# A change to a kernel

A Trainium2 kernel in Tile. Each change is traced through the code before it is run; then its result is given, and at the end why.

## The inputs

From the reference program:

~~~python
D_MODEL = 1024
BATCH = 1
SEQ = 1024
DEPTH = 1
N_MIXERS = 2
EPS = 1e-6
GDN_QK_HEADS = 8
GDN_V_HEADS = 16
GDN_HEAD_DIM = 128
GDN_CONV = 4
GDN_CHUNK = 64
GDN_QK_W = GDN_QK_HEADS * GDN_HEAD_DIM
GDN_V_W = GDN_V_HEADS * GDN_HEAD_DIM
GDN_CONV_W = 2 * GDN_QK_W + GDN_V_W
GDN_IN = GDN_CONV_W + GDN_V_W + 2 * GDN_V_HEADS
NSA_HEADS = 16
NSA_GROUPS = 4
NSA_HPG = NSA_HEADS // NSA_GROUPS
NSA_HEAD_DIM = 64
NSA_CMP_LEN = 32
NSA_CMP_STRIDE = 16
NSA_SLC_LEN = 64
NSA_TOP_K = 8
NSA_WINDOW = 512
NSA_QBLOCK = 128
NSA_Q_W = NSA_HEADS * NSA_HEAD_DIM
NSA_KV_W = NSA_GROUPS * NSA_HEAD_DIM
NSA_IN = 2 * NSA_Q_W + 6 * NSA_KV_W + 3 * NSA_HEADS
REL_BUCKETS = 32
REL_MAX_DIST = 128
NEG_INF = -1e30
kernel_name = 'hybrid_gdn_nsa_adaln'
_drawn_inputs = setup_inputs
def setup_inputs(seed: int = 0) -> dict:
    key = jax.random.key(seed)
    ks = jax.random.split(key, 20)
    n_a = (DEPTH + N_MIXERS - 1) // N_MIXERS
    n_b = DEPTH // N_MIXERS
    nrm = lambda k, shape, scale: jax.random.normal(k, shape, jnp.float32) * scale
    dt = jnp.exp(jax.random.uniform(ks[7], (n_a, GDN_V_HEADS), jnp.float32, math.log(1e-3), math.log(1e-1)))
    return {
        'x': nrm(ks[0], (BATCH, SEQ, D_MODEL), 1.0),
        'c': nrm(ks[1], (BATCH, D_MODEL), 1.0),
        'ada_w': nrm(ks[2], (DEPTH, D_MODEL, 3 * D_MODEL), D_MODEL ** -0.5),
        'ada_b': nrm(ks[3], (DEPTH, 3 * D_MODEL), 0.01),
        'norm_g': 1.0 + nrm(ks[4], (DEPTH, D_MODEL), 0.05),
        'gdn_w_in': nrm(ks[5], (n_a, D_MODEL, GDN_IN), D_MODEL ** -0.5),
        'gdn_conv_w': nrm(ks[6], (n_a, GDN_CONV, GDN_CONV_W), GDN_CONV ** -0.5),
        'gdn_a_log': jnp.log(jax.random.uniform(ks[8], (n_a, GDN_V_HEADS), jnp.float32, 1.0, 16.0)),
        'gdn_dt_bias': dt + jnp.log(-jnp.expm1(-dt)),
        'gdn_norm_w': 1.0 + nrm(ks[9], (n_a, GDN_HEAD_DIM), 0.05),
        'gdn_w_out': nrm(ks[10], (n_a, GDN_V_W, D_MODEL), GDN_V_W ** -0.5),
        'nsa_w_in': nrm(ks[11], (n_b, D_MODEL, NSA_IN), D_MODEL ** -0.5),
        'nsa_cmp_pos': nrm(ks[12], (n_b, 2, NSA_CMP_LEN, NSA_HEAD_DIM), 0.1),
        'nsa_cmp_w1': nrm(ks[13], (n_b, 2, NSA_CMP_LEN * NSA_HEAD_DIM, NSA_HEAD_DIM), (NSA_CMP_LEN * NSA_HEAD_DIM) ** -0.5),
        'nsa_cmp_w2': nrm(ks[14], (n_b, 2, NSA_HEAD_DIM, NSA_HEAD_DIM), NSA_HEAD_DIM ** -0.5),
        'nsa_w_out': nrm(ks[15], (n_b, NSA_Q_W, D_MODEL), NSA_Q_W ** -0.5),
        'rel_bias': nrm(ks[16], (REL_BUCKETS, NSA_HEADS), 0.5),
        'final_g': 1.0 + nrm(ks[17], (D_MODEL,), 0.05),
    }
def setup_inputs(seed=0):
    import zlib
    import numpy as np
    out = dict(_drawn_inputs(seed))
    spreads = {}
    factors = {'ada_b': 5.087}
    for name, (base, spread) in spreads.items():
        noise = np.random.default_rng([zlib.crc32(name.encode()), seed]).standard_normal(out[name].shape)
        drawn = base * np.exp(spread * noise) if base else spread * noise
        out[name] = jnp.asarray(drawn.astype(out[name].dtype))
    for name, factor in factors.items():
        out[name] = (out[name] * factor).astype(out[name].dtype)
    return out
~~~

## The kernel

This version passes the check below. Parts that the changes do not touch are left out, as marked.

~~~python
import itertools
from contextlib import ExitStack
import concourse.bass as bass
import concourse.tile as tile
from concourse import mybir
from concourse._compat import with_exitstack
from concourse.masks import make_identity
F32 = mybir.dt.float32
F32R = mybir.dt.float32r
BF16 = mybir.dt.bfloat16
AF = mybir.ActivationFunctionType
ALU = mybir.AluOpType
PSUM = bass.MemoryType.PSUM
DRAM = bass.MemoryType.DRAM
P = 128
EPS = 1e-6
NEG = -1e30
XB, WB = 8, 3
WA0 = 7
EV_ACT = (0, 1, 3, 5)
KV = (0, 0, 6, 6, 6, 6, 6, 7)
WARM = 14
PRE = (3, 5)
ND, ND0 = 3, 2
ZQ = (3, 2, 2, 2, 2, 2, 2, 1, 0)
RG = 1
LAG, ZB, WGB, OB = 3, 5, 2, 3
EARLY, NLAST = 4, 3
NE = 15
# ... lines 30 to 44 stand in the diff
            if a.end is None:
                return None
            t = max(t, a.end + (LATS if a.eng == self.eng else LAT))
# ... lines 48 to 59 stand in the diff
        return op
    def mark(self):
        op = Op()
        op.end = self.now
        return op
    def hold(self, tag, readers):
        ops = []
        self.held.setdefault(tag, []).append((ops, readers))
        return ops
    def avail(self, tag, bufs):
        left = [(o, n) for o, n in self.held.get(tag, []) if len(o) < n or any(not self.done(a) for a in o)]
        self.held[tag] = left
        return len(left) < bufs
    def done(self, *ops):
        return all(o is None or (o.end is not None and o.end + LATP <= self.now) for o in ops)
    def advance(self, upto):
        while True:
            best = None
            for eng, q in self.queue.items():
                if not q:
                    continue
                free = self.free.get(eng, 0)
                ready = [(max(t, free), op) for op in q[:80] if (t := op.start()) is not None]
# ... lines 83 to 86 left out
                if best is None or t < best[0]:
                    best = (t, eng, op)
            if best is None or best[0] > upto:
                return
            t, eng, op = best
            self.queue[eng].remove(op)
            op.fn()
            if op.table and op.table != self.table:
                t, self.table = t + TABLE, op.table
            op.end = t + op.cost
            if eng in self.free:
                self.free[eng] = op.end
    def flush(self):
        while any(self.queue.values()):
            self.now += 1000
            self.advance(self.now)
@with_exitstack
def gdn_layer(ctx: ExitStack, tc: tile.TileContext, x, c, ada_w, ada_b, norm_g, w_in, conv_w, a_log, dt_bias,
              norm_w, w_out, final_g, out):
    nc = tc.nc
    B, T, D = x.shape
    KT = D // P
    NT = T // P
    HQ = 8
    HV = 16
    NTAP = conv_w.shape[1]
    TH = 512
    NHALF = T // TH
    NCT = 32
    Z0 = NCT * P
# ... lines 117 to 120 left out
    const = ctx.enter_context(tc.tile_pool(name="const", bufs=1))
    wpool = ctx.enter_context(tc.tile_pool(name="wpool", bufs=2))
# ... lines 123 to 133 left out
    nc.gpsimd.affine_select(triu, ones, pattern=[[1, P]], compare_op=ALU.is_ge, fill=0.0, base=0,
                            channel_multiplier=-1)
    mask = const.tile([P, P], F32, name="mask")
# ... lines 137 to 142 left out
    GS = [P, NT, HV]
    beta = const.tile(GS, F32, name="beta")
    ngc = const.tile(GS, F32, name="ngc")
# ... lines 146 to 153 left out
    def h_part(hf, part, dtype=F32R):
        name = f"h{hf}{part}"
        return hpool.tile([P, 4, TH], dtype, name=name, tag=name, bufs=1)
# ... lines 157 to 159 left out
        nc.gpsimd.tensor_tensor(lo, raw, hi.bitcast(F32), op=ALU.subtract)
    wv = w_in.rearrange("(k p) n -> p k n", p=P)
    ahead = {}
    def load_w(c0, m, pool, hi_tag="whi", lo_tag="wlo", bufs=2):
        if c0 in ahead:
            return ahead.pop(c0)
        hi = pool.tile([P, KT, P], F32R, name=hi_tag, tag=hi_tag, bufs=bufs)
        lo = pool.tile([P, KT, P], F32R, name=lo_tag, tag=lo_tag, bufs=bufs)
        for k4 in range(0, KT, 4):
            ks = slice(k4, k4 + 4)
            raw = wpool.tile([P, 4, P], F32, name="wraw", tag="wraw", bufs=3)
# ... lines 171 to 173 left out
    def project_k(w, m, half, ps, k):
        hi, lo = w
# ... lines 176 to 182 left out
        return pp.tile(list(shape), F32, name=tag, tag=tag, bufs=nbuf.get(tag, 1))
    p0 = ExitStack()
    q0 = p0.enter_context(tc.tile_pool(name="q0", bufs=1))
    rows = q0.tile([41, P], F32, name="rows")
# ... lines 187 to 235 left out
    def ada_slice(wa, accs, ks=range(KT), k0=0):
# ... lines 237 to 254 left out
    def modulate(i):
# ... lines 256 to 267 left out
        for hf in range(NHALF):
            s = slice(hf * TH, (hf + 1) * TH)
            nc.scalar.activation(xT[:, i, s], xT[:, i, s], AF.Identity, scale=scale_c[:, i:i + 1],
                                 bias=shift_c[:, i:i + 1])
# ... lines 272 to 279 left out
        for hf in range(NHALF):
# ... lines 281 to 285 left out
    def gates(ptb, held):
# ... lines 287 to 292 left out
        V = lambda fn, *after, cost=330: order.put("dve", cost, fn, after, rank=0)
        A = lambda fn, *after: order.put("act", 350, fn, after, table="exp")
        order.put("pool", 300, lambda: nc.gpsimd.tensor_tensor(below, ones, triu, op=ALU.subtract))
        h0 = order.put("act", 300, lambda: nc.scalar.copy(pba, ptb[:, :, 3 * HV:]), holds=held)
        h1 = order.put("act", 300, lambda: nc.scalar.copy(pbb, ptb[:, :, 2 * HV:3 * HV]), holds=held)
        h0 = V(lambda: nc.vector.tensor_tensor(pba, pba, ptb[:, :, HV:2 * HV], op=ALU.add), h0)
# ... lines 299 to 325 left out
        order.gc = order.put("sp", DMA, lambda: nc.sync.dma_start(out=gc_dram.rearrange("h n c -> (h n) c"), in_=grow),
                             (a,))
# ... lines 328 to 332 left out
        order.gate = (d, e, f, b)
# ... lines 334 to 340 left out
    def first_w(j, load=False):
        c0, m = first[j]
        if load:
            raw = q0.tile([P, D], F32, name="w0raw", tag="xt", bufs=XB)[:, :KT * m].rearrange("p (k n) -> p k n", n=m)
# ... lines 345 to 350 left out
    def first_lo(j):
        hi, lo = w0[j][:, :, 0], w0[j][:, :, 1]
        nc.vector.tensor_tensor(lo, raw0[j], hi.bitcast(F32), op=ALU.subtract)
# ... lines 354 to 364 left out
    with tc.manual_schedule(engines={nc.tensor.engine, nc.vector.engine, nc.scalar.engine, nc.gpsimd.engine}):
# ... lines 366 to 400 left out
        for i in range(KT):
# ... lines 402 to 410 left out
            for hf in range(NHALF):
                first_project(i, 2, hf)
            units += [(i, j, hf) for hf in range(NHALF) for j in range(2)]
            if i == 0:
# ... lines 415 to 417 left out
                nc.scalar.activation(nea, nea, AF.Exp)
            if i in PRE:
                c0 = (9, 1)[PRE.index(i)] * P
                ahead[c0] = load_w(c0, P, wpool)
# ... lines 422 to 425 left out
    cp = ctx.enter_context(tc.tile_pool(name="cp", bufs=2))
# ... lines 427 to 431 left out
    order = Order()
    order.table = "exp"
    act, vec, pool = (lambda fn, n, *after, **kw: order.put("act", AC.get(n, n), fn, after, **kw),
                      lambda fn, n, *after, **kw: order.put("dve", VC.get(n, n), fn, after, **kw),
                      lambda fn, n, *after, **kw: order.put("pool", n, fn, after, **kw))
    load = lambda fn, *after, **kw: order.put("sp", DMA, fn, after, **kw)
    done, free = order.done, lambda tag: order.avail(tag, nbuf.get(tag, 1))
    rings = {}
    def ring(tag, bufs):
        r = rings.setdefault(tag, [])
        r.append([])
        return (r[-bufs - 1] if len(r) > bufs else []), r[-1]
# ... lines 444 to 461 stand in the diff
                                                                     op1=ALU.add), 512, *d)]
            mine += d
            self.prev = xb, a
            return act(lambda: nc.scalar.activation(dst, dst, AF.Silu), 512, *d, table="silu")
    def new_kq():
        return [cp.tile([P, 2, TH], F32, name="kq", tag="kq", bufs=4) for _ in range(NHALF)]
    wq, wready = [], {}
    def loader():
        while True:
            yield lambda: bool(wq) and order.avail("w", 2)
            c0 = wq.pop(0)
            held = order.hold("w", 1)
            if c0 in ahead:
                wready[c0] = ahead.pop(c0), (), held
                continue
            hi = wpool.tile([P, KT, P], F32R, name="whi", tag="whi", bufs=2)
            lo = wpool.tile([P, KT, P], F32R, name="wlo", tag="wlo", bufs=2)
            ops = []
            for k4 in range(0, KT, 4):
                yield lambda: order.avail("wraw", 3)
                raw = wpool.tile([P, 4, P], F32, name="wraw", tag="wraw", bufs=3)
                r = order.hold("wraw", 1)
                ks = slice(k4, k4 + 4)
                d = load(lambda raw=raw, ks=ks, c0=c0: nc.sync.dma_start(out=raw, in_=wv[:, ks, c0:c0 + P]))
                a = act(lambda raw=raw, ks=ks, hi=hi: nc.scalar.copy(hi[:, ks], raw), 512, d, rank=2)
                ops.append(vec(lambda raw=raw, ks=ks, hi=hi, lo=lo: nc.vector.tensor_tensor(
                    lo[:, ks], raw, hi[:, ks].bitcast(F32), op=ALU.subtract), 720, a, rank=2, holds=r))
            wready[c0] = (hi, lo), ops, held
    def project(c0, half, last):
        yield lambda: c0 in wready and done(*wready[c0][1]) and free("pj")
        (hi, lo), _, held = wready[c0]
        ps, ph = bank("pj"), order.hold("pj", 1 if c0 >= Z0 else 2)
        for k in range(KT):
            for n, (a, b) in enumerate(((hi, h_hi), (hi, h_lo), (lo, h_hi))):
                nc.tensor.matmul(ps, lhsT=a[:, k], rhs=b[half][k // 4][:, k % 4], start=(k == 0 and n == 0),
                                 stop=(k == KT - 1 and n == 2))
                order.now += MM
                if k < KT - 1 or n < 2:
                    yield None
        if last:
            held.append(order.mark())
        return ps, ph
    def trans(readers):
        return bank("tr", (P, 4, P)), order.hold("tr", readers)
    class Group:
        def __init__(self, gi):
            self.kq, self.kqop = None, [[None, None] for _ in range(NHALF)]
            self.gated = [0, 0]
            self.passed = [Op() for _ in range(NHALF)]
            self.vop, self.ats, self.inverted = {}, None, [False, False]
            self.nop, self.TTop, self.normed, self.left = [], {}, False, None
        def gone(self):
            return self.left is not None and all(o.end is not None for o in self.left)
    def proj_kq(gi, G):
        G.kq = []
        old = Gs[gi - 2] if gi > 1 else None
        for j, ct in ((0, 8 + gi), (1, gi)):
            cv = Conv(ct)
            for hf in range(NHALF):
                if j == 0:
                    yield lambda: not old or done(old.passed[hf])
                    G.kq.append(cp.tile([P, 2, TH], F32, name="kq", tag="kq", bufs=4))
                ps, ph = yield from project(ct * P, hf, hf == NHALF - 1)
                G.kqop[hf][j] = cv(ps, ph, G.kq[hf][:, j], [old.passed[hf]] if old else [])
                yield None
    def norms(gi, G):
        G.em, G.ktok, G.rinv, G.oeps, G.brk, G.bkd, G.TT = [], [], [], [], [], [], []
        h0 = 2 * gi
        yield lambda: hasattr(order, "gate") and done(*order.gate, order.gc) and (gi < 2 or Gs[gi - 2].gone())
        em = cp.tile([P, 2, NT, P], F32, name="em", tag="em", bufs=2)
        d = load(lambda: nc.sync.dma_start(
# ... lines 533 to 543 stand in the diff
        G.normed = True
    def half_norms(h0, G, em, hf):
        n0 = 4 * hf
        ssk = cp.tile([P, 4], F32, name="ssk", tag="ssk")
        ssq = cp.tile([P, 4], F32, name="ssq", tag="ssq")
        ktok = cp.tile([P, 4, P], F32, name="ktok", tag="ktok", bufs=4)
        yield lambda: G.kqop[hf][0] and done(G.kqop[hf][0]) and free("tr")
        pk, held = trans(5)
        for j in range(4):
            nc.tensor.transpose(pk[:, j], G.kq[hf][:, 0, j * P:(j + 1) * P], ident)
        order.now += TP
        kt = act(lambda: nc.scalar.copy(ktok, pk), 512, holds=held)
        k = [act(lambda j=j: nc.scalar.activation(pk[:, j], pk[:, j], AF.Square, accum_out=ssk[:, j:j + 1]), 282,
                 kt, holds=held) for j in range(4)]
        yield lambda: G.kqop[hf][1] and done(G.kqop[hf][1]) and free("tr")
        pq, held = trans(4)
        for j in range(4):
            nc.tensor.transpose(pq[:, j], G.kq[hf][:, 1, j * P:(j + 1) * P], ident)
        order.now += TP
        q = [act(lambda j=j: nc.scalar.activation(pq[:, j], pq[:, j], AF.Square, accum_out=ssq[:, j:j + 1]), 282,
                 holds=held) for j in range(4)]
# ... lines 565 to 568 left out
        d = vec(lambda: nc.vector.tensor_scalar_add(ssk, ssk, EPS), 150, *k)
        r = pool(lambda: nc.gpsimd.tensor_tensor(rinv, ssk, pos_half[:, :4], op=ALU.pow), 1000, d)
        d = vec(lambda: nc.vector.reciprocal(ssk, ssk), 180, r)
        o = vec(lambda: nc.vector.tensor_scalar(oeps, ssq, EPS, EPS * P, op0=ALU.add, op1=ALU.mult), 150, *q)
        b = vec(lambda n0=n0: nc.vector.tensor_tensor(
            brk, beta[:, n0:n0 + 4, h0:h0 + 2], ssk[:, :, None].to_broadcast([P, 4, 2]), op=ALU.mult), 170, d)
        f = vec(lambda n0=n0: nc.vector.tensor_tensor(bkd, brk, kdec[:, n0:n0 + 4, h0:h0 + 2], op=ALU.mult), 170, b)
        G.nop.append((kt, r, o, b, f))
        for have, new in ((G.em, em[:, :, n0:n0 + 4]), (G.ktok, ktok), (G.rinv, rinv), (G.oeps, oeps), (G.brk, brk),
                          (G.bkd, bkd)):
            have.append(new)
    def stage_a(gi, G):
        yield lambda: G.nop
        kq, ats, old = G.kq, [], Gs[gi - 1] if gi else None
        D1 = dram.tile([16, P, 32], F32, name="D1", tag="D1", bufs=2)
        D2 = dram.tile([16, 4, 16, 2, 32], F32, name="D2", tag="D2", bufs=2)
        G.emop2, st1 = [], []
        for hf in range(NHALF):
            yield lambda: len(G.nop) > hf
            em, brk = G.em[hf], G.brk[hf]
            at, ops = None, []
            for j in range(4):
# ... lines 591 to 596 left out
                a = [vec(lambda h=h, j=j, pg2=pg2, at=at, em=em, brk=brk: nc.vector.scalar_tensor_tensor(
                    at[:, 2 * j + h], pg2[:, 0], brk[:, j, h:h + 1], em[:, h, j], op0=ALU.mult, op1=ALU.mult), 128,
                         holds=held) for h in range(2)]
# ... lines 600 to 626 left out
        G.d2 = [load(lambda p=p: nc.sync.dma_start(out=D2[:, :, :, p, :].rearrange("u b m i -> (u b) m i"),
                                                   in_=tb[64 * p:64 * p + 64]), *d) for p in range(2)]
        G.ats, G.D2, G.inverted = ats, D2, [False, False]
        yield from levels(gi, G, 0)
        yield from levels(gi, G, 1)
    def levels(gi, G, hf):
# ... lines 633 to 646 left out
        pa, held = trans(2)
# ... lines 648 to 653 left out
        order.now += 700
        pn = cp.tile([P, 8, 32], F32, name="pn", tag="pn2", bufs=1)
        n = [act(lambda: nc.scalar.mul(pn[32:64], pa[32:64, :, :32], -1.0), 370, rank=0, holds=held),
             vec(lambda: nc.vector.tensor_scalar_mul(pn[96:128], pa[96:128, :, :32], -1.0), 430, rank=0, holds=held)]
        yield lambda: done(*n) and free("tr")
        px, held = trans(3)
# ... lines 660 to 664 left out
        order.now += 700
        x = [vec(lambda: nc.vector.transpose(TE[32:64, :, 0:32], px[0:32, :, :32]), 440, rank=0, holds=held)]
        x += [vec(lambda: nc.vector.tensor_copy(tt[0:32, :, 32:64], px[0:32, :, :32]), 400, x[0], rank=0, holds=held),
              vec(lambda: nc.vector.tensor_copy(tt[64:96, :, 96:128], px[64:96, :, :32]), 400, x[0], rank=0, holds=held)]
        yield lambda: done(x[0]) and free("tr")
        pb, held = trans(1)
# ... lines 671 to 673 left out
        order.now += 800
        pn2 = cp.tile([P, 8, 64], F32, name="pn2", tag="pn2", bufs=1)
        m = act(lambda: nc.scalar.mul(pn2[64:128], pb[64:128], -1.0), 590, rank=0, holds=held)
        yield lambda: done(m, *x) and free("tr")
        pc, held = trans(1)
# ... lines 679 to 681 left out
        order.now += 800
        G.TTop[hf] = vec(lambda: nc.vector.tensor_copy(tt[0:64, :, 64:128], pc[0:64]), 620, rank=0, holds=held)
        G.inverted[hf] = True
        yield None
    def values(gi, G, more):
        G.vtok = []
        def turn(vT, h, hf, over):
            pv, held = trans(1)
            for j in range(4):
                nc.tensor.transpose(pv[:, j], vT[:, j * P:(j + 1) * P], ident)
            order.now += TP
            over.end = order.now
            G.vop[hf, h] = vec(lambda: nc.vector.tensor_tensor(
# ... lines 695 to 704 stand in the diff
                    ps, ph = yield from project(ct * P, hf, hf == NHALF - 1)
                    yield lambda: len(waiting) < VB
                    vT = cp.tile([P, TH], F32, name="vT", tag="vT", bufs=VB)
                    old, mine = ring("vT", VB)
# ... lines 709 to 714 stand in the diff
        waiting = []
        source = itertools.chain(tiles(), more or [])
        end = object()
        y = next(source, end)
        while y is not end:
            if ready():
                turn(*waiting.pop(0)[1:])
                yield None
            elif y is None:
                yield None
                y = next(source, end)
            else:
                yield lambda: y() or ready()
                if y():
                    y = next(source, end)
# ... lines 730 to 733 left out
    def out_gate(head, G):
        for hf in range(NHALF):
            ps, ph = yield from project(Z0 + head * P, hf, hf == NHALF - 1)
            yield lambda: order.avail("sz", 2)
            sz, held = cp.tile([P, TH], F32, name="sz", tag="sz"), order.hold("sz", 1)
            def store(hf=hf, sz=sz):
                nc.sync.dma_start(out=z_dram[head, :, hf * TH:(hf + 1) * TH], in_=sz)
                G.gated[hf] += 1
            load(store, act(lambda ps=ps, sz=sz: nc.scalar.activation(sz, ps, AF.Silu), 512, rank=0, table="silu",
                            holds=ph), holds=held)
            yield None
    late, zs = [], {}
    def fetch():
        for G, gi, n, *_ in late:
            if (gi, n) not in zs and len(zs) < ZB and G.gated[n // 4] == 2:
                z = cp.tile([P, 2, P], F32, name="z", tag="z", bufs=ZB)
                zs[gi, n] = z, load(lambda z=z, n=n, h=2 * gi: nc.sync.dma_start(
                    out=z, in_=z_dram[h:h + 2, :, n * P:(n + 1) * P].rearrange("h e t -> e h t")))
    def finish():
        G, gi, n, o, op = late.pop(0)
        pot, held = bank("pot", (P, 2, P)), order.hold("pot", 1)
        for h in range(2):
            nc.tensor.transpose(pot[:, h], o[:, h], ident)
        order.now += M2
        oT, stored = cp.tile([P, 2, P], F32, name="oT", tag="oT", bufs=OB), order.hold("oT", 1)
        z, zo = zs.pop((gi, n))
        a = act(lambda: nc.scalar.mul(oT, pot, normw_c), 470, holds=held)
# ... lines 761 to 770 left out
    def scan(gi, G):
        h0 = 2 * gi
# ... lines 773 to 793 left out
        for n in range(NT):
# ... lines 795 to 802 left out
            if n > 0:
                nc.tensor.matmul(pks[:, 0], lhsT=kq[:, 0, js], rhs=st, start=True, stop=True)
                order.now += M4
                r = cp.tile([P, 2, P], F32, name="r", tag="r", bufs=1)
                ro = [vec(lambda h=h, n=n, pks=pks, r=r, vtok=vtok, j=j: nc.vector.scalar_tensor_tensor(
                    r[:, h], pks[:, 0, h], negc[:, n, h0 + h:h0 + h + 1], vtok[:, j, h], op0=ALU.mult, op1=ALU.add), 128,
                          rank=-1) for h in range(2)]
                second(*pend)
                if n < NT - 1:
                    sg = cp.tile([P, 2, P], F32, name="sg", tag="sg", bufs=1)
                    sgo = pool(lambda n=n, sg=sg: nc.gpsimd.tensor_tensor(
                        sg, st, gle[:, n, hs, None].to_broadcast([P, 2, P]), op=ALU.mult), 800, rank=0)
            else:
                r, ro = vtok[:, 0], []
            yield lambda: hf in G.TTop and done(*ro, G.TTop[hf], G.nop[hf][4], *G.emop2) and free("oq")
# ... lines 818 to 824 left out
            order.now += 2 * M2
            if n < NT - 1:
                vd = cp.tile([P, 2, P], F32, name="vd", tag="vd")
                vdo = vec(lambda pts=pts, vd=vd, bkd=bkd, j=j: nc.vector.tensor_tensor(
                    vd, pts, bkd[:, j, :, None].to_broadcast([P, 2, P]), op=ALU.mult), 256, rank=-1)
            vo = [act(lambda h=h, pts=pts, vh=vh, brk=brk, j=j: nc.scalar.mul(vh[:, h], pts[:, h], brk[:, j, h:h + 1]),
                      128, rank=0) for h in range(2)]
            oo = []
            if n > 0:
                nc.tensor.matmul(po[:, 0], lhsT=kq[:, 1, js], rhs=st, start=True, stop=True)
                order.now += M4
                oo = [act(lambda h=h, po=po, o=o, n=n: nc.scalar.mul(o[:, h], po[:, 0, h],
                                                                    egc[:, n, h0 + h:h0 + h + 1]), 128,
                          holds=held) for h in range(2)]
            if j == 3:
                G.passed[hf].end = order.now
            if n < NT - 1:
                yield lambda: done(vdo)
                nc.tensor.matmul(pks[:, 1], lhsT=G.ktok[hf][:, j], rhs=vd, start=True, stop=True)
                order.now += M4
                if n == 0:
                    sto = act(lambda pks=pks: nc.scalar.copy(st, pks[:, 1]), 256, rank=-1)
                else:
                    sto = vec(lambda pks=pks, sg=sg: nc.vector.tensor_tensor(st, sg, pks[:, 1], op=ALU.add), 256, sgo,
                              rank=-1)
# ... lines 850 to 856 stand in the diff
        yield lambda: Gs[RG - 1].left is not None
        gate_c = const.tile([P, KT], F32, name="gate_c")
        last = None
        for i in range(KT):
            accs = cp.tile([P, 2, P], F32, name="accg", tag="accg", bufs=1)
            for k4 in range(0, KT, 4):
                wa = cp.tile([P, 4, P], F32, name="wag", tag="wag", bufs=WGB)
                old, mine = ring("wag", WGB)
                d = load(lambda wa=wa, k4=k4, i=i: nc.sync.dma_start(out=wa, in_=av[:, k4:k4 + 4, 2, i]), *old)
                for k in range(k4, k4 + 4):
                    a = accs[:, k % 2]
                    if k < 2:
                        f = lambda a=a, wa=wa, k=k, k4=k4: nc.vector.tensor_scalar_mul(a, wa[:, k - k4], cols[:, k:k + 1])
                    else:
                        f = lambda a=a, wa=wa, k=k, k4=k4: nc.vector.scalar_tensor_tensor(
                            a, wa[:, k - k4], cols[:, k:k + 1], a, op0=ALU.mult, op1=ALU.add)
                    d = vec(f, 128, d, *([last] if k < 2 else []), rank=3)
                mine.append(d)
            d = vec(lambda accs=accs: nc.vector.tensor_tensor(accs[:, 0], accs[:, 0], accs[:, 1], op=ALU.add), 128, d,
                    rank=3)
            yield lambda: done(d) and free("tr")
            pg, held = trans(1)
            nc.tensor.matmul(pg[:, 0, 0:1], lhsT=accs[:, 0], rhs=ones[:, 0:1], start=True, stop=True)
            order.now += M2
            last = vec(lambda pg=pg, i=i: nc.vector.tensor_tensor(gate_c[:, i:i + 1], pg[:, 0, 0:1],
                                                                 cols[:, 32 + i:33 + i], op=ALU.add), 170, holds=held)
        yield lambda: done(last) and free("tr")
        pg, held = trans(1)
        nc.tensor.transpose(pg[:KT, 1], gate_c, ident)
        order.now += M2
        gate_r = cp.tile([KT, P], F32, name="gate_r", tag="accg", bufs=1)
        d = act(lambda: nc.scalar.copy(gate_r, pg[:KT, 1]), 250, holds=held)
        order.resid = load(lambda: nc.sync.dma_start(out=gate_dram, in_=gate_r), d)
        yield None
    def load_wo(kt, hf, hl):
        whi, wlo = hl
        raw = wpool.tile([P, TH], F32, name="woraw", tag="wraw", bufs=3)
        nc.sync.dma_start(out=raw, in_=w_out[kt * P:(kt + 1) * P, hf * TH:(hf + 1) * TH])
        nc.scalar.copy(whi, raw)
        (nc.vector if kt % 2 else nc.gpsimd).tensor_tensor(wlo, raw, whi.bitcast(F32), op=ALU.subtract)
        return whi, wlo
    def load_wo2(kt):
        hl = [wpool.tile([P, D], F32R, name=n, tag=t, bufs=2) for n, t in (("wohi", "whi"), ("wolo", "wlo"))]
        ww = []
        for hf in range(2):
            s = slice(hf * TH, (hf + 1) * TH)
            raw = wpool.tile([P, TH], F32, name="woraw", tag="wraw", bufs=3)
            nc.sync.dma_start(out=raw, in_=w_out[kt * P:(kt + 1) * P, s])
            split(raw, hl[0][:, s], hl[1][:, s])
            ww.append((hl[0][:, s], hl[1][:, s]))
        return ww
    def load_g(kt, tg, hl, pool=cp, tag="vT", bufs=2):
        src = pool.tile([P, TH], F32, name="gsrc", tag=tag, bufs=bufs)
        nc.sync.dma_start(out=src, in_=o_dram[kt, :, tg * TH:(tg + 1) * TH])
        ghi, glo = hl
        nc.scalar.copy(ghi, src)
        nc.vector.tensor_tensor(glo, src, ghi.bitcast(F32), op=ALU.subtract)
        return ghi, glo
    def out_product(acc, t, gw, ww, first, last):
        (ghi, glo), (whi, wlo) = gw, ww
        ts = slice(t * P, (t + 1) * P)
        for n, (a, b) in enumerate(((ghi, whi), (ghi, wlo), (glo, whi))):
            nc.tensor.matmul(acc, lhsT=a[:, ts], rhs=b, start=(first and n == 0), stop=(last and n == 2))
    wos, gos, rows32 = [], [], []
    rows_of = lambda tg, t: slice((tg * 4 + t) * P, (tg * 4 + t + 1) * P)
    xrs = {}
    def gated_add(acc, yt, tg, t, hf):
        s = slice(hf * TH, (hf + 1) * TH)
        nc.vector.tensor_tensor(yt[:, s], acc, gate_b[:, s], op=ALU.mult)
        nc.vector.tensor_tensor(yt[:, s], yt[:, s], xrs[tg, t][:, s], op=ALU.add)
    def x_rows(tg):
        if tg == 0:
            ts = rows32[2:]
        else:
            ts = [cp.tile([P, D], F32, name="xr", tag="kq", bufs=4) for _ in range(2)]
            both = cp.tile([P, 2, D], F32, name="xr2", tag="em", bufs=2)
            ts += [both[:, 0], both[:, 1]]
        for t in range(4):
            nc.sync.dma_start(out=ts[t], in_=x[rows_of(tg, t), :])
# ... lines 936 to 952 stand in the diff
            held = order.hold("sz", 1)
            ghi, glo = gos[kt]
            d = load(lambda: nc.sync.dma_start(out=src, in_=o_dram[kt, :, tg * TH:(tg + 1) * TH]))
            a = act(lambda: nc.scalar.copy(ghi, src), 512, d, last, rank=0)
            gop[tg, kt] = vec(lambda: nc.vector.tensor_tensor(glo, src, ghi.bitcast(F32), op=ALU.subtract), 512, a,
                              rank=0, holds=held)
        def w(kt, hf):
            whi, wlo = wset[hf][kt]
            raw = wpool.tile([P, TH], F32, name="woraw", tag="wraw", bufs=3)
            held = order.hold("wraw", 1)
            d = load(lambda: nc.sync.dma_start(out=raw, in_=w_out[kt * P:(kt + 1) * P, hf * TH:(hf + 1) * TH]))
            a = act(lambda: nc.scalar.copy(whi, raw), 512, d, last, rank=0)
            lo = lambda e: e.tensor_tensor(wlo, raw, whi.bitcast(F32), op=ALU.subtract)
# ... lines 966 to 978 stand in the diff
                g(kt, tg)
                if tg == 0:
# ... lines 981 to 1006 stand in the diff
                        out_product(acc, t, gos[kt], wset[hf][kt], kt == 0, kt == EARLY - 1)
                        order.now += 3 * 227
# ... lines 1009 to 1016 stand in the diff
                    mine.append(pool(lambda xr=xr, s=s, tmp=tmp: nc.gpsimd.tensor_tensor(xr[:, s], xr[:, s], tmp,
                                                                                        op=ALU.add), 1290, d, xop[tg, t]))
                    if tg == 0 and n == 3 and t == 1:
                        order.early0 = True
                    yield None
    class Run:
        def __init__(self, gen):
            self.gen, self.wait, self.over = gen, None, False
# ... lines 1025 to 1030 stand in the diff
                self.over = True
            return True
    def drive(runs, must):
        idle = 0
        while not all(r.over for r in must):
            order.advance(order.now)
            if any(r.step() for r in runs):
                idle = 0
            else:
# ... lines 1040 to 1046 stand in the diff
    rows = []
    for gi in range(-1, HQ):
        heads, zheads = zheads[:ZQ[gi + 1]], zheads[ZQ[gi + 1]:]
        tiles = [16 + 2 * (gi + 1) + h for h in range(2)] if gi + 1 < HQ else []
        pair = [8 + gi + 2, gi + 2] if gi + 2 < HQ else []
        zc = [Z0 + h * P for h in heads]
        wq += ([c * P for c in pair + tiles] + zc) if gi < 0 else zc + [c * P for c in tiles + pair]
    with tc.manual_schedule(engines=ORDERED(nc)):
        order.now = 2500
        held = order.hold("tr", 4)
        streams0 = gates(ptb0, held)
        Gs[0].kq = new_kq()
        for j, ct in ((0, 8), (1, 0)):
            cv = Conv(ct)
            for hf in range(NHALF):
                Gs[0].kqop[hf][j] = cv(acc0[j][hf], order.hold("pj", 2) if j == 0 else [], Gs[0].kq[hf][:, j],
                                       tag="vtok", bufs=3)
        chain = itertools.chain.from_iterable
        def done_projecting():
            order.projecting = False
            yield None
        def others(gi):
            if gi + 1 < HQ and gi > 0:
                yield proj_kq(gi + 1, Gs[gi + 1])
            yield from itertools.islice(zgates, sum(ZQ[:2]) if gi == 0 else ZQ[gi + 1])
            if gi == HQ - 1:
                yield done_projecting()
        zgates = iter(zgates)
        scans = Run(chain(scan(gi, G) for gi, G in enumerate(Gs)))
        finishing, last = Run(outputs()), Run(early())
        drive([Run(loader()), Run(early_loads()), Run(streams0), scans, finishing,
               Run(chain(stage_a(gi, G) for gi, G in enumerate(Gs))), Run(chain(norms(gi, G) for gi, G in enumerate(Gs))),
               Run(residual_gate()),
               Run(chain([proj_kq(1, Gs[1])] + [values(gi, G, chain(others(gi))) for gi, G in enumerate(Gs)])), last],
# ... lines 1081 to 1087 stand in the diff
    for tg in range(2):
        acc = [[bank(banks[2 * t + hf]) for hf in range(2)] for t in range(4)]
        for kt in range(EARLY, HV - NLAST):
            ww = load_wo2(kt)
            gw = load_g(kt, tg, [cp.tile([P, TH], F32R, name=n, tag=t, bufs=b)
                                 for n, t, b in (("ghi", "ktok", 4), ("glo", "vtok", 3))])
            for t in range(4):
                for hf in range(2):
                    out_product(acc[t][hf], t, gw, ww[hf], kt == EARLY, False)
        if wlast is None:
            wos += [[cp.tile([P, TH], F32R, name=n, tag=t, bufs=b)
                        for n, t, b in (("wohi", "sz", 2), ("wolo", ("pn2", "tb")[hf], 1))] for hf in range(1)]
            wlast = [[load_wo(kt, hf, wos[2 * i + hf]) for hf in range(2)] for i, kt in enumerate(last)]
        glast = [load_g(kt, tg, gos[i]) for i, kt in enumerate(last)]
        def finish(rs, yt, ss, end):
            nc.vector.tensor_scalar(ss[:, 0:1], ss[:, 0:1], ss[:, 1:2], EPS, op0=ALU.add, op1=ALU.add)
            nc.gpsimd.tensor_tensor(ss[:, 0:1], ss[:, 0:1], neg_half[:, :1], op=ALU.pow)
            for hf in range(2):
                s = slice(hf * TH, (hf + 1) * TH)
                if end:
                    nc.vector.scalar_tensor_tensor(yt[:, s], yt[:, s], ss[:, 0:1], fg[:, s], op0=ALU.mult,
                                                   op1=ALU.mult)
                else:
                    nc.scalar.mul(yt[:, s], yt[:, s], ss[:, 0:1])
                    nc.gpsimd.tensor_tensor(yt[:, s], yt[:, s], fg[:, s], op=ALU.mult)
                nc.sync.dma_start(out=out[0, rs, s], in_=yt[:, s])
        with tc.manual_schedule(engines={nc.vector.engine}):
            for t in range(4):
                if tg == 0:
                    yt = cp.tile([P, D], F32, name="yt", tag=("at", "at", "ua", "at")[t], bufs=(2, 2, 1, 2)[t])
# ... lines 1118 to 1120 left out
                xr = xrs[tg, t]
                for hf in range(2):
                    for i, kt in enumerate(last):
                        out_product(acc[t][hf], t, glast[i], wlast[i][hf], False, i == NLAST - 1)
                    gated_add(acc[t][hf], yt, tg, t, hf)
                    s = slice(hf * TH, (hf + 1) * TH)
                    nc.scalar.activation(xr[:, s], yt[:, s], AF.Square, scale=D ** -0.5, accum_out=ss[:, hf:hf + 1])
                finish(rows_of(tg, t), yt, ss, t == 3)
_INS = ["x", "c", "ada_w", "ada_b", "norm_g", "gdn_w_in", "gdn_conv_w", "gdn_a_log", "gdn_dt_bias", "gdn_norm_w",
        "gdn_w_out", "final_g"]
def kernel(**inputs):
# ... lines 1132 to 1136 left out
    for name in _INS:
        a = np.ascontiguousarray(inputs[name])
        arrays[f"in_{name}"] = a
        args.append(nc.dram_tensor(f"in_{name}", a.shape, mybir.dt.from_np(a.dtype), kind="ExternalInput").ap())
    args.append(nc.dram_tensor("out_0", inputs["x"].shape, F32, kind="ExternalOutput").ap())
# ... lines 1142 to 1145 left out
~~~

## The check

Each version is built for the chip and then run in the instruction-level simulator with its race detector on. The run must end, and the outputs must be finite and agree with the reference within bounds. A version can fail by a data race, a semaphore race, a deadlock, NaN or inf, wrong values, a read of memory that it has not written, or a refusal by the build. The simulator fills memory that was never written with NaN and refuses most reads of bytes that still belong to an earlier tile. Tile gives a tile its slot at its first write; tiles of one tag take their slots in the order in which the code first writes them, while other ready work may be reordered; a deadlock over slots is found when the kernel is built.

## Change 1, to the kernel above

~~~diff
--- before.py
+++ after.py
@@ -30,15 +30,15 @@
 VB = 2
 ORDERED = lambda nc: {nc.tensor.engine, nc.vector.engine, nc.scalar.engine, nc.gpsimd.engine, nc.sync.engine}
 MM, M4, M2, TP = 231, 430, 218, 436
-LATS, LAT, LATP, LATE = 50, 200, 300, 380
+LATS, LAT, LATP, LATE = 50, 200, 360, 380
 DMA = 2800
 TABLE = 1283
-AC = {512: 560, 256: 400, 128: 250}
-VC = {512: 750, 256: 360, 128: 280}
+AC = {512: 590, 256: 430, 128: 300}
+VC = {512: 755, 256: 385, 128: 300}
 class Op:
     def __init__(self, eng=None, cost=0, fn=None, after=(), rank=1, table=None, t0=0):
         self.eng, self.cost, self.fn, self.after, self.rank, self.table = eng, cost, fn, after, rank, table
-        self.t0, self.end = t0, None
+        self.t0, self.end, self.owner = t0, None, None
     def start(self):
         t = self.t0
         for a in self.after:
@@ -48,12 +48,13 @@
         return t
 class Order:
     def __init__(self):
-        self.now, self.table = 0, "silu"
+        self.now, self.table, self.owner = 0, "silu", None
         self.free = {"act": 0, "dve": 0, "pool": 0}
         self.queue = {"act": [], "dve": [], "pool": [], "sp": []}
         self.held = {}
     def put(self, eng, cost, fn, after=(), rank=1, table=None, holds=None):
         op = Op(eng, cost, fn, [a for a in after if a is not None], rank, table, self.now + LATE)
+        op.owner = self.owner
         self.queue[eng].append(op)
         if holds is not None:
             holds.append(op)
@@ -444,18 +445,18 @@
     class Conv:
         def __init__(self, ct):
             self.ct, self.prev = ct, None
-        def __call__(self, ps, held, dst, before=(), tag="xb", bufs=2):
+        def __call__(self, ps, held, dst, before=(), tag="xb", bufs=3):
             xb = cp.tile([P, TH + NTAP - 1], F32, name="xb", tag=tag, bufs=bufs)
             old, mine = ring(tag, bufs)
             if self.prev is None:
-                o = pool(lambda: nc.gpsimd.memset(xb[:, 0:NTAP - 1], 0.0), 110, *old)
+                o = vec(lambda: nc.vector.memset(xb[:, 0:NTAP - 1], 0.0), 100, *old, rank=0)
             else:
                 px, op = self.prev
                 o = vec(lambda: nc.vector.tensor_copy(xb[:, 0:NTAP - 1], px[:, TH:]), 150, op, *old, rank=0)
                 rings[tag][-2].append(o)
             a = act(lambda: nc.scalar.copy(xb[:, NTAP - 1:], ps), 512, *old, rank=0, holds=held)
             tp = taps[:, :, self.ct:self.ct + 1]
-            d = act(lambda: nc.scalar.mul(dst, ps, tp[:, NTAP - 1]), 580, *before, rank=0, holds=held)
+            d = act(lambda: nc.scalar.mul(dst, ps, tp[:, NTAP - 1]), 640, *before, rank=0, holds=held)
             d = [d, a, o]
             for j in range(NTAP - 1):
                 d = [vec(lambda j=j: nc.vector.scalar_tensor_tensor(dst, xb[:, j:j + TH], tp[:, j], dst, op0=ALU.mult,
@@ -533,11 +534,17 @@
             out=em.rearrange("p h n c -> p (h n c)"),
             in_=gc_dram[h0:h0 + 2].rearrange("h n c -> (h n c)")[None, :].to_broadcast([P, 2 * T])))
         d = order.put("sp", 2500, lambda: None, (d,))
-        e = [vec(lambda n=n, h=h: nc.vector.scalar_tensor_tensor(
-            em[:, h, n], em[:, h, n], ngc[:, n, h0 + h:h0 + h + 1], mask, op0=ALU.add, op1=ALU.add), 128, d, rank=2)
-             for n in range(NT) for h in range(2)]
-        G.emop = [[act(lambda x=em[:, h, n:n + 4]: nc.scalar.activation(x, x, AF.Exp), 512, *e[2 * n:2 * n + 8], rank=2,
-                       table="exp") for h in range(2)] for n in range(0, NT, 4)]
+        G.emop = []
+        for n in range(0, NT, 4):
+            f = []
+            for h in range(2):
+                e = [act(lambda n=n, h=h: nc.scalar.activation(em[:, h, n], em[:, h, n], AF.Exp,
+                                                               bias=ngc[:, n, h0 + h:h0 + h + 1]), 128, d, rank=2,
+                         table="exp") for n in range(n, n + 4)]
+                f.append(pool(lambda x=em[:, h, n:n + 4]: nc.gpsimd.affine_select(
+                    x, x, pattern=[[0, 4], [1, P]], compare_op=ALU.is_ge, fill=0.0, base=0, channel_multiplier=-1),
+                              1000, *e))
+            G.emop.append(f)
         for hf in range(NHALF):
             yield from half_norms(h0, G, em, hf)
             yield None
@@ -695,10 +702,12 @@
                 G.vtok[hf][:, :, h], pv, G.rinv[hf][:, :, None].to_broadcast([P, 4, P]), op=ALU.mult), 620,
                 G.nop[hf][1], rank=0, holds=held)
         def tiles():
-            for h in range(2):
-                ct = 16 + 2 * gi + h
-                cv = Conv(ct)
-                for hf in range(NHALF):
+            cvs = [Conv(16 + 2 * gi + h) for h in range(2)]
+            places = [(h, hf) for h in range(2) for hf in range(NHALF)]
+            if gi == HQ - 1:
+                places = [(h, hf) for hf in range(NHALF) for h in range(2)]
+            for h, hf in places:
+                    ct, cv = 16 + 2 * gi + h, cvs[h]
                     if h == 0:
                         yield lambda: 2 * gi + hf < 3 or done(Gs[gi - 2 + hf].passed[1 - hf])
                         G.vtok.append(cp.tile([P, 4, 2, P], F32, name="vtok", tag="vtok", bufs=3))
@@ -709,6 +718,7 @@
                     over = Op()
                     mine.append(over)
                     waiting.append((cv(ps, ph, vT, old), vT, h, hf, over))
+                    order.halves += gi == HQ - 1
                     yield None
         def ready():
             return waiting and done(waiting[0][0]) and len(G.nop) > waiting[0][3] and free("tr")
@@ -850,7 +860,7 @@
             pend = (n, po, vh, vo, o, oo, held)
             yield lambda: done(*vo)
         second(*pend)
-        G.left = [op for q in order.queue.values() for op in q]
+        G.left = [op for q in order.queue.values() for op in q if op.owner is order.owner]
         yield None
     never = Op()
     def residual_gate():
@@ -936,17 +946,12 @@
             xrs[tg, t] = ts[t]
     wset, wop, gop, xop = [[], []], {}, {}, {}
     def early_loads():
-        yield lambda: not order.projecting
+        yield lambda: order.halves == 2
         t0 = [h_part(0, n) for n in ("hia", "hib", "loa", "lob")]
         for kt in range(4):
             wos.append((t0[0][:, kt], t0[1][:, kt]))
             gos.append((t0[2][:, kt], t0[3][:, kt]))
-        t1 = h_part(1, "hia")
-        wos.append((t1[:, 0], t1[:, 1]))
-        gos.append((t1[:, 2], t1[:, 3]))
-        for n in ("hib", "loa", "lob"):
-            t1 = h_part(1, n, F32)
-            rows32.extend(t1[:, i:i + 2].rearrange("p a b -> p (a b)") for i in (0, 2))
+        wset[0] = wos[:EARLY]
         last = order.mark()
         def g(kt, tg):
             src = cp.tile([P, TH], F32, name="gsrc", tag="sz", bufs=2)
@@ -966,13 +971,7 @@
             wop[hf, kt] = (vec(lambda: lo(nc.vector), 512, a, holds=held) if kt % 2 else
                            pool(lambda: lo(nc.gpsimd), 1290, a, rank=0, holds=held))
         for tg in range(2):
-            if tg == 0:
-                wset[0] = wos[:EARLY]
-                for i in range(EARLY // 2):
-                    hi, lo = [wpool.tile([P, 2, TH], F32R, name=n, tag=t, bufs=2)
-                              for n, t in (("wohi", "whi"), ("wolo", "wlo"))]
-                    wset[1] += [(hi[:, n], lo[:, n]) for n in range(2)]
-            else:
+            if tg:
                 yield lambda: order.early0 and Gs[HQ - 2].gone()
             for kt in range(EARLY):
                 yield lambda: order.avail("sz", 2)
@@ -981,26 +980,38 @@
                     yield lambda: order.avail("wraw", 3)
                     w(kt, 0)
             if tg == 0:
+                yield lambda: not order.projecting
+                last = order.mark()
+                t1 = h_part(1, "hia")
+                wos.append((t1[:, 0], t1[:, 1]))
+                gos.append((t1[:, 2], t1[:, 3]))
+                for n in ("hib", "loa", "lob"):
+                    t1 = h_part(1, n, F32)
+                    rows32.extend(t1[:, i:i + 2].rearrange("p a b -> p (a b)") for i in (0, 2))
                 xop["gate"] = load(lambda: nc.sync.dma_start(
                     out=rows32[0], in_=gate_dram.rearrange("k p -> (k p)")[None, :].to_broadcast([P, D])), last)
+                for i in range(EARLY // 2):
+                    hi, lo = [wpool.tile([P, 2, TH], F32R, name=n, tag=t, bufs=2)
+                              for n, t in (("wohi", "whi"), ("wolo", "wlo"))]
+                    wset[1] += [(hi[:, n], lo[:, n]) for n in range(2)]
                 ts = rows32[2:]
             else:
                 ts = [cp.tile([P, D], F32, name="xr", tag="kq", bufs=4) for _ in range(2)]
                 both = cp.tile([P, 2, D], F32, name="xr2", tag="em", bufs=2)
                 ts += [both[:, 0], both[:, 1]]
             for t in range(4):
+                if tg == 0:
+                    yield lambda: order.avail("wraw", 3)
+                    w(t, 1)
                 xop[tg, t] = load(lambda t=t, tg=tg, ts=ts: nc.sync.dma_start(out=ts[t], in_=x[rows_of(tg, t), :]), last)
                 xrs[tg, t] = ts[t]
-            if tg == 0:
-                for kt in range(EARLY):
-                    yield lambda: order.avail("wraw", 3)
-                    w(kt, 1)
+        xop["g"] = load(lambda: nc.sync.dma_start(out=rows32[1], in_=final_g[None, :].to_broadcast([P, D])), last)
     def early():
         for tg in range(2):
             for n in range(4):
                 hf = (0, 0, 1, 1)[n] ^ tg
                 for t in ((0, 1), (2, 3), (2, 3), (0, 1))[n]:
-                    yield lambda: free("pj") and (tg, 0) in gop and (hf, 0) in wop
+                    yield lambda: free("pj") and (tg, 0) in gop and (hf, 0) in wop and (tg, t) in xop
                     acc, held = bank("pj"), order.hold("pj", 1)
                     for kt in range(EARLY):
                         yield lambda: (tg, kt) in gop and (hf, kt) in wop and done(gop[tg, kt], wop[hf, kt])
@@ -1009,8 +1020,8 @@
                         if kt < EARLY - 1:
                             yield None
                     s = slice(hf * TH, (hf + 1) * TH)
-                    tmp = cp.tile([P, TH], F32, name="tmp", tag="xb")
-                    old, mine = ring("xb", 2)
+                    tmp = cp.tile([P, TH], F32, name="tmp", tag="xb", bufs=3)
+                    old, mine = ring("xb", 3)
                     d = vec(lambda acc=acc, s=s, tmp=tmp: nc.vector.tensor_tensor(tmp, acc, rows32[0][:, s], op=ALU.mult),
                             512, *old, xop["gate"], rank=0, holds=held)
                     xr = xrs[tg, t]
@@ -1025,6 +1036,7 @@
         def step(self):
             if self.over or self.wait and not self.wait():
                 return False
+            order.owner = self
             try:
                 self.wait = next(self.gen)
             except StopIteration:
@@ -1040,7 +1052,7 @@
                 order.now += 50
                 idle += 1
                 assert idle < 20000, [r.gen for r in must if not r.over]
-    order.projecting, order.early0 = True, False
+    order.projecting, order.early0, order.halves = True, False, 0
     Gs = [Group(gi) for gi in range(HQ)]
     zgates = [out_gate(head, Gs[head // 2]) for head in range(HV)]
     zheads = list(range(HV))
@@ -1081,7 +1093,6 @@
               [scans, finishing, last])
         order.flush()
     gate_b, fg = rows32[:2]
-    nc.sync.dma_start(out=fg, in_=final_g[None, :].to_broadcast([P, D]))
     banks = ["pj", "pj", "tr", "tr", "ks", "oq", "ts", "pot"]
     last = range(HV - NLAST, HV)
     wlast = None
~~~

### Trace

1. Inventory, in diff order.
- Cost constants change (`LATP` 300 to 360, `AC`, `VC`); `Op` and `Order` gain `owner`.
- `Conv`: tag `xb` gets 3 buffers instead of 2; the head memset moves from pool to dve.
- `norms`: add, mask and Exp become Exp with bias `ngc`, then `affine_select` in place on `em`.
- `values.tiles`: both `Conv` objects are made first; the last group runs half by half; `order.halves` counts.
- `G.left` keeps only ops of the scan's own `Run`.
- `early_loads`: half-0 `h` buffers are retaken at `halves == 2`; half 1, `rows32` and the `whi`/`wlo` tiles come after `projecting` clears; the `final_g` load moves in.
- `early`: waits for `(tg, t) in xop`; `tmp` uses 3 `xb` slots.
- `Run.step` sets `order.owner`; `order.halves` is initialised; the late `fg` DMA is removed.

2. Constants and `owner`. The constants steer only the issue order; Tile still derives semaphores from accesses. `op.owner = self.owner` is read in `put`, after `self.owner` is set to None in `Order.__init__`. Calls before `drive` (`gates`, the four first convolutions) therefore carry None or run lazily inside a `Run`. No missing attribute.

3. `Conv` memset. `nc.vector.memset(xb[:, 0:NTAP - 1], 0.0)` writes 3 fp32 columns of SBUF, legal on VectorE. It stays in `o`, and `d = [d, a, o]` keeps the first tap behind it. One more `xb` buffer is 515*4 = 2060 bytes per partition plus padding; the total cannot be formed from the printed lines.

4. Does every `xb` tile keep its reader record now that the last group interleaves? Four trips of group 7, numbering its tiles from 0:
- (h0,hf0) writes xb0.
- (h1,hf0) writes xb1.
- (h0,hf1) writes xb2, reading `px` = xb0. `rings[tag][-2].append(o)` puts this reader on xb1's entry, not xb0's.
- (h1,hf1) writes xb3 in xb0's slot, with `old` = xb0's entry, which lacks that reader.

So the record is off by one. Can xb3's write be issued before the copy out of xb0? The copy is queued on dve with rank 0, behind xb0's finished `a` and xb2's old entry. xb3's ops are queued only after another `project`, 24 matmuls at `MM` = 231, about 5.5 us, with `order.advance` running between steps. xb2's old entry belongs to an earlier convolution, which must retire anyway. The copy is issued well earlier, and Tile then orders the slot by its accesses. For `tmp` taking xb1's slot, the misplaced reader is again long gone, since `early` needs loads and a product first. With two buffers this order would have overwritten a tile still needed; with three it does not.

5. Two weights held at once in group 7. `project(30, hf0)` then `project(31, hf0)` need both pairs; `order.avail("w", 2)` and `bufs=2` allow exactly two, and each is released by `held.append(order.mark())` on the second half. All other projections are earlier: `ZQ` sums to 3+2*6+1 = 16, and `others(6)` takes the last gate head before `values(7)`. No third pair is awaited, so no stall.

6. `vtok` and the `turn` order. `h == 0` in each half appends `G.vtok[hf]`; for places (0,0),(1,0),(0,1),(1,1) the index matches. `waiting` is bounded by `VB` = 2 and drained first-in first-out. The condition `2 * gi + hf < 3 or done(...)` is unchanged.

7. Half-0 `h` retaken early. `halves` reaches 2 after both half-0 projections have emitted their matmuls. Does anything read half 0 later? By step 5 gate heads and kq are done, and the remaining two trips use half 1. The new tiles wait for those matmuls through Tile's slot release. `wos` and `gos` 0 to 3 exist before `g` and `w(kt, 0)`.

8. Later half. After `projecting` clears, `t1` takes the half-1 slots, `rows32[0]` and `[1]` come from `hib`, and `rows32[2:]` gives the four x rows. `early` uses `rows32[0]` only after `(tg, t) in xop`, which follows the gate load. `whi`/`wlo` are free by then. `w(t, 1)` now precedes each x row and still awaits `wraw`. `wset[1]` is filled before `w(0, 1)`.

9. `G.left` filter. It guards reuse of `em` and similar tiles through `gone()`. Dropped ops belong to other runs: the scan already waited for `G.TTop`, `G.nop` and `G.emop2`, and `finish` touches `o`, `z` and `oT`, not `em`. Tile still tracks the true accesses.

10. `em`. Old: (gc_c + ngc_p) + mask, Exp. New: Exp with bias `ngc[:, n, h]`, a [P,1] fp32 operand, legal on ScalarE (the Trainium skill's ScalarE page gives func(scale*in + bias)). Then `affine_select` keeps c - p >= 0 over `[[0, 4], [1, P]]`, which is the rule that built `triu`, here on SBUF by GpSimd. `G.emop` stays [half][head], and the `range(n, n + 4)` of the comprehension is evaluated outside it, so each trip covers four chunks.

11. Values in the dropped triangle. For c < p the exponent is a positive sum of decays over as many as 127 steps. With rates up to 16 and dt up to 0.1, some head can pass 88, where fp32 Exp gives inf. Does inf survive? The select replaces those elements by `fill=0.0`; it does not multiply them, so no inf*0 arises on the printed meaning, and consumers follow `emop`, which holds the pool ops. The kept triangle has nonpositive exponents, as before. Whether a passing inf in an intermediate is itself flagged is not shown; the stated demand is finite outputs.

12. Weighing. The orderings close. The riskiest new access is the unmasked Exp in `em`, closed by the `affine_select` with `fill=0.0` before any reader in `emop`; the remaining doubt is a finiteness check on that transient inf, then SBUF space. The forecast is a pass.

Verdict before the run: it passes the check (chance of passing: 64 in 100).

### Result

The version produced NaN or inf.

~~~text
NonfiniteError: dt.float32@em_4592_set:[[2048, 128], [1, 128]]_acted has 109 nonfinite elements, 0.665283203125%
~~~

## Trying a fix

Step 11 found it: the message's `em`, row pitch 2048, is one `[128, 128]` block left by `Exp`, and its 109 nonfinite elements are the transient overflow. The repair must mask `em` before `Exp`, while keeping the `ngc` bias and the pool select.

~~~diff
--- before.py
+++ after.py
@@ -539,10 +539,12 @@
             f = []
             for h in range(2):
-                e = [act(lambda n=n, h=h: nc.scalar.activation(em[:, h, n], em[:, h, n], AF.Exp,
-                                                               bias=ngc[:, n, h0 + h:h0 + h + 1]), 128, d, rank=2,
-                         table="exp") for n in range(n, n + 4)]
-                f.append(pool(lambda x=em[:, h, n:n + 4]: nc.gpsimd.affine_select(
-                    x, x, pattern=[[0, 4], [1, P]], compare_op=ALU.is_ge, fill=0.0, base=0, channel_multiplier=-1),
-                              1000, *e))
+                e = pool(lambda x=em[:, h, n:n + 4]: nc.gpsimd.affine_select(
+                    x, x, pattern=[[0, 4], [1, P]], compare_op=ALU.is_ge, fill=NEG, base=0, channel_multiplier=-1),
+                         1000, d)
+                for m in range(n, n + 4):
+                    e = act(lambda m=m, h=h: nc.scalar.activation(em[:, h, m], em[:, h, m], AF.Exp,
+                                                                  bias=ngc[:, m, h0 + h:h0 + h + 1]), 128, e, rank=2,
+                            table="exp")
+                f.append(e)
             G.emop.append(f)
         for hf in range(NHALF):
~~~

The select now puts `NEG` in the dropped triangle, so `Exp` gives 0 there; the kept exponents are nonpositive. Four chained `Exp` calls follow each select, and `G.emop` holds the last, so no reader is issued before all four. No tile is added. The changed issue order, the misplaced `xb` reader of step 4 and the narrowed `G.left` could still expose a fault that the early stop hid. Chance of passing: 77 in 100.

The patched version passed the check.

The passing run confirms that selecting before `Exp` clears the fault; the patched version was not run on a chip. It is a cure: no inf is made. The `Exp` bias and the pool select stay, but each group's four `Exp` calls now follow the select and one another. That readers wait on `G.emop` rests on left-out lines. The misplaced reader record in `rings[tag][-2].append(o)` (step 4) remains to be mended.

## Why change 1 failed

The check lists "NaN or inf" among its failures without limiting it to outputs, and the run shows it applied to an activation's own result. An element that a later `fill=0.0` replaces therefore still has to be finite. Before the change, `op0=ALU.add, op1=ALU.add` put `mask` into `em` ahead of `AF.Exp`.

On a chip (not run) likely only the checker objects: the select overwrites those elements before the readers behind `emop`.

The trace in hindsight. Step 11 reached the place and then let it go. It computed that "some head can pass 88, where fp32 Exp gives inf" and closed on the select replacing those elements. It added: "Whether a passing inf in an intermediate is itself flagged is not shown; the stated demand is finite outputs." That reading is too narrow beside the check's own list of failures. The figures already in step 11 (up to 127 steps, rate 16, step 0.1, a product of about 203) then pointed to a failure.

Step 12 called the Exp "closed by the `affine_select`", although that instruction acts after the activation has already written the inf. Step 10 wrote out both orders, mask before Exp and select after it, but left the dropped triangle to step 11.

The ring recount of step 4 and the gate sum of step 5 hold. The last sentence of step 4 is wrong in its failure: Tile gives a tile its slot at its first write, and at xb2's first write xb0 and xb1 would both still have a reader to come, so two buffers would likely have ended in a deadlock over slots, not in a tile overwritten unseen.

To carry over. When a change moves a mask from before an Exp to after it, bound the exponent on the masked elements with the inputs' ranges, and ask whether the check also looks at intermediates.
